# Hybrid layer: state-space branch and attention branch, gated merge, layer norm

A Trainium2 kernel in Tile, and a series of changes to it. Each change is traced through the code, then its result is given.

The kernel projects the tokens with split `hi`/`lo` float32r weights in `dense`, three 384-column chunks per call, and evacuates each PSUM chunk through ScalarE or VectorE. While these projections run, a generator held by `Flow` issues the other work of the branch: `group` for the state-space heads, then `pair` for two attention heads at a time, following a timed `plan`. Each pair leaves five closing steps (`s_out`, `norms`, `norm_rows`, `normed`, `store`) in `lazy["after"]`, and the next pair's plan calls them through `last(i)`. Tile adds the semaphores and gives slots by tag, and the attention loop runs under `tc.manual_schedule()`, so where a slot's last reader and the slot's next writer are on one engine, the reader has to be issued before the writer. Branch outputs go to DRAM tiles such as `ym_d` and `ya_d`, which the merge at the end loads, gates, projects and normalises.

## The inputs

The reference program's inputs, by name, type and shape:

~~~text
x_prompt: float32 [1, 1024, 1024]
x_sample: float32 [8, 16, 1024]
cache_k: float32 [1, 8, 1024, 16, 64]
cache_v: float32 [1, 8, 1024, 16, 64]
cache_logf: float32 [1, 8, 1024, 16]
state_ssm: float32 [1, 8, 32, 64, 128]
state_conv: float32 [1, 8, 3, 4096]
w_in: float32 [1, 1024, 12336]
conv_w: float32 [1, 4, 4096]
conv_b: float32 [1, 4096]
dt_bias: float32 [1, 32]
a_log: float32 [1, 32]
d_skip: float32 [1, 32]
mnorm_w: float32 [1, 2048]
b_f: float32 [1, 16]
b_merge: float32 [1, 2048]
w_br_m: float32 [1, 2048, 1024]
w_br_a: float32 [1, 1024, 1024]
w_out: float32 [1, 1024, 1024]
ln_g: float32 [1, 1024]
ln_b: float32 [1, 1024]
~~~

## The kernel

This version passes the check below. Parts that the changes do not touch are left out, as marked.

~~~python
from contextlib import ExitStack
import numpy as np
import concourse.bacc as bacc
import concourse.bass as bass
import concourse.tile as tile
from concourse import mybir
from concourse._compat import with_exitstack
from concourse.bass_utils import run_bass_kernel_spmd
F32 = mybir.dt.float32
F32R = mybir.dt.float32r
BF16 = mybir.dt.bfloat16
AF = mybir.ActivationFunctionType
ALU = mybir.AluOpType
PSUM = bass.MemoryType.PSUM
DRAM = bass.MemoryType.DRAM
P = 128
D = 1024
KT = 8
SEQ = 1024
NB = 8
NS = 8
T = SEQ + P
CW = 384
NCH = 3
PAD = 3
SW = 19
EPS = 1e-5
DN_ALPHA = 2.0 ** 0.25
BIG = 1.0e30
QSCALE = -0.125
GATES_SSD = 4
GATES_FOX = 4
Z0, XS0, B0, C0, DT0 = 0, 2048, 4096, 5120, 6144
Q0, K0, V0, F0, G0, MM0, MA0 = 6176, 7200, 8224, 9248, 9264, 10288, 11312
GROUP_ORDER = ("z0", "x0", "x1", "z1", "b", "c")
def in_tiles():
    order = []
    for g in range(8):
        at = {"z0": Z0 + 256 * g, "z1": Z0 + 256 * g + 128, "x0": XS0 + 256 * g, "x1": XS0 + 256 * g + 128,
              "b": B0 + 128 * g, "c": C0 + 128 * g}
        order += [(at[n], 0.5 if n[0] == "z" else None) for n in GROUP_ORDER]
    gates = [(MM0 + 128 * j, 0.5) for j in range(8)] + [(MA0 + 128 * j, 0.5) for j in range(8)]
    order += gates[:GATES_SSD]
    for hp in range(8):
        if hp:
            order.append(gates[GATES_SSD + hp - 1])
        order += [(G0 + 128 * hp, 0.5), (Q0 + 128 * hp, QSCALE), (K0 + 128 * hp, None)]
    return order + gates[GATES_SSD + 7:]
def conv_order():
    return [ct for g in range(8) for ct in (2 * g, 2 * g + 1, 16 + g, 24 + g)]
CONST_COLS = {}
# ... lines 52 to 73 left out
def masks():
    i = np.arange(P)
    st, t = i // 16, i % 16
    b4, q = i // 32, i % 16
    out = []
    for half in range(2):
        out.append(~((st[None, :] == (4 * half + b4)[:, None]) & (t[None, :] <= q[:, None])))
    out.append(i[:, None] > i[None, :])
    return np.ascontiguousarray(np.stack([np.where(m, BIG, 0.0) for m in out], 1).astype(np.float32))
class Flow:
    def __init__(self):
        self.gen, self.wait, self.later = None, 0.0, []
    def spend(self, ticks):
        self.wait -= ticks
    def start(self, gen):
        self.drain()
        self.gen, self.wait = gen, 1.0
    def step(self):
        try:
            ticks = next(self.gen)
            self.wait += ticks
        except StopIteration:
            self.gen = None
    def tick(self):
        for item in self.later[:]:
            item[0] -= 1
            if item[0] <= 0:
                self.later.remove(item)
                item[1]()
        self.wait -= 1.0
        while self.gen is not None and self.wait <= 0:
            self.step()
    def after(self, ticks, fn):
        self.later.append([ticks, fn])
    def drain(self):
        while self.gen is not None:
            self.step()
        while self.later:
            self.later.pop(0)[1]()
@with_exitstack
def trunk_step(ctx: ExitStack, tc: tile.TileContext, I, O):
    nc = tc.nc
    ve, ac, po, te, sy = nc.vector, nc.scalar, nc.gpsimd, nc.tensor, nc.sync
    dr = ctx.enter_context(tc.tile_pool(name="dr", bufs=1, space=DRAM))
    ps = ctx.enter_context(tc.tile_pool(name="ps", bufs=1, space=PSUM))
    tp_stack = ExitStack()
    pt_pool = dict.fromkeys("tyu", tp_stack.enter_context(tc.tile_pool(name="pst", bufs=1, space=PSUM)))
    cp = ctx.enter_context(tc.tile_pool(name="cp", bufs=1))
    wp = ctx.enter_context(tc.tile_pool(name="wp", bufs=2))
    flow = Flow()
    lazy = {}
    def pt(tag, name):
        return pt_pool.get(tag, ps).tile([P, 512], F32, tag=tag, name=name, bufs=lazy.get("bufs", {}).get(tag, 2))
    banks = ["d"]
    def bank(name):
        banks.append(banks.pop(0))
        return pt(banks[-1], name)
    def ch(c):
        return slice(c * CW, (c + 1) * CW)
    ym_d = dr.tile([16, P, T], F32, name="ym_d")
    ya_d = dr.tile([8, P, T], F32, name="ya_d")
    ss_d = dr.tile([8, T], F32, name="ss_d")
    rs_d = dr.tile([8, T], F32, name="rs_d")
    mn_d = dr.tile([8, 4, 2, 256], F32, name="mn_d")
    cs_d = dr.tile([P, SEQ + P], F32, name="cs_d")
    up_d = dr.tile([8, P, 768], F32, name="up_d")
    ac_d = dr.tile([32, T], F32, name="ac_d")
    rc_d = dr.tile([8, 4, 2, 256], F32, name="rc_d")
    gate_d = dr.tile([16, P, T], F32, name="gate_d")
    v_d = dr.tile([9, P, D], F32, name="v_d")
    ident = cp.tile([P, P], F32, name="ident")
    ident_bf = cp.tile([P, P], BF16, name="ident_bf")
    ckt = cp.tile([P, 8, 16], F32, name="ckt")
    dcol = cp.tile([P, 16], F32, name="dcol")
    mcol = cp.tile([P, 16], F32, name="mcol")
    bcol = cp.tile([P, 16], F32, name="bcol")
    epst = cp.tile([P, 1], F32, name="epst")
# ... lines 151 to 154 left out
    def fetch():
        if todo:
            src, scale, cols = todo.pop(0)
            i = count[0]
            count[0] += 1
            raw = wp.tile([P, 1024], F32, tag="wr", name=f"wr{i}", bufs=1)
            sy.dma_start(raw[:, :cols], src)
            raws.append((i, raw, scale, cols))
    def split(more=True):
# ... lines 164 to 166 left out
        hi = wp.tile([P, 1024], F32R, tag="wh", name=f"wh{i}")
        lo = wp.tile([P, 1024], F32R, tag="wl", name=f"wl{i}")
        with tc.high_priority(6000):
            if scale is None:
                ac.copy(hi[:, :cols], raw[:, :cols])
                lazy.get("sub", po).tensor_tensor(lo[:, :cols], raw[:, :cols], hi[:, :cols].bitcast(F32), ALU.subtract)
            else:
                ac.mul(hi[:, :cols], raw[:, :cols], scale)
                ve.scalar_tensor_tensor(lo[:, :cols], raw[:, :cols], scale, hi[:, :cols].bitcast(F32),
# ... lines 176 to 179 left out
    def next_w():
        w = ready.pop(0)
        split()
        return w
# ... lines 184 to 194 left out
    xp = ctx.enter_context(tc.tile_pool(name="xp", bufs=1))
    def x_slots(name):
        return [(xp.tile([P, KT, CW], F32R, tag=f"xhi{c}", name=f"{name}h{c}"),
                 xp.tile([P, KT, CW], F32R, tag=f"xlo{c}", name=f"{name}l{c}")) for c in range(NCH)]
    def dense(rhs, evac):
        hi, lo = next_w()
        for c in range(NCH):
            d = bank(f"d{count[0]}_{c}")[:, :CW]
            passes(d, KT, lambda k: (hi[:, k * P:(k + 1) * P], lo[:, k * P:(k + 1) * P]),
                   lambda k: (rhs[c][0][:, k, :], rhs[c][1][:, k, :]), lambda: evac(c, d))
    X = x_slots("x")
    ssd_stack = ExitStack()
    s1 = ssd_stack.enter_context(tc.tile_pool(name="s1", bufs=1))
    nacum = s1.tile([P, 9, 32], F32, name="nacum")
    wdt = s1.tile([P, 9, 32], F32, name="wdt")
    dtm = s1.tile([P, 9, 32], F32, name="dtm")
    ea = s1.tile([P, 8, 32], F32, name="ea")
    eas = s1.tile([P, 8, 32], F32, name="eas")
    xac = s1.tile([P, 32], F32, name="xac")
    ones = s1.tile([P, 32], F32, name="ones")
    cw = s1.tile([P, 32, 4], F32, name="cw")
    cb = s1.tile([P, 32], F32, name="cb")
    ncol = I["const"].shape[1]
    cst = s1.tile([P, ncol], F32, name="cst")
    ceo = s1.tile([P, 2, 4, 2, 16], F32, name="ceo")
    def C(n):
        at, w = CONST_COLS[n]
        return cst[:, at:at + w]
    pro_stack = ExitStack()
    pp = pro_stack.enter_context(tc.tile_pool(name="pp", bufs=1, side="right"))
    dbf = pp.tile([P, 48], F32, name="dbf")
    alog = pp.tile([P, 32], F32, name="alog")
    dsk = pp.tile([P, 32], F32, name="dsk")
    clf = pp.tile([P, 8, P], F32, name="clf")
    sfx = pp.tile([P, SEQ + 1], F32, name="sfx")
    nsf = pp.tile([P, SEQ], F32, name="nsf")
    catm = pp.tile([P, 9, 48], F32, name="catm")
    ff = pp.tile([16, P], F32, name="ff")
    pre = pp.tile([P, 8, 16], F32, name="pre")
    acf = pp.tile([32, T], F32, name="acf")
    cpro = pp.tile([P, I["const2"].shape[1]], F32, name="cpro")
    fones = pp.tile([P, P], F32, name="fones")
    v_stack = ExitStack()
    vp = v_stack.enter_context(tc.tile_pool(name="vp", bufs=1))
    wv = [(vp.tile([P, D], F32R, name=f"vh{k}"), vp.tile([P, D], F32R, name=f"vl{k}")) for k in range(KT)]
    def CP(n):
        at, w = CONST_COLS[n]
        return cpro[:, at:at + w]
    def load_x(c, k, n):
        ks = slice(k, k + n)
        xr = vp.tile([P, 2, CW], F32, tag="xr", name=f"xr{c}_{k}", bufs=3)
        sy.dma_start(xr[:, 0:n], I["xT"][c][:, ks, :])
        ac.copy(X[c][0][:, ks, :], xr[:, 0:n])
        ve.tensor_tensor(X[c][1][:, ks, :], xr[:, 0:n], X[c][0][:, ks, :].bitcast(F32), ALU.subtract)
    def load_wv(k, n):
        ns = slice(512 * n, 512 * n + 512)
        raw = vp.tile([P, 512], F32, tag="wvr", name=f"wvr{k}_{n}", bufs=4)
        sy.dma_start(raw[:], I["wv"][k][:, ns])
        ac.copy(wv[k][0][:, ns], raw[:])
        ve.tensor_tensor(wv[k][1][:, ns], raw[:], wv[k][0][:, ns].bitcast(F32), ALU.subtract)
    def by_tokens(d, b, k, wh, wl):
        c, js = b // 3, slice(b % 3 * P, b % 3 * P + P)
        xh, xl = X[c][0][:, k, js], X[c][1][:, k, js]
        te.matmul(d, xh, wh, start=(k == 0), stop=False)
        te.matmul(d, xh, wl, start=False, stop=False)
        te.matmul(d, xl, wh, start=False, stop=(k == KT - 1))
    def value_product(d, b, n, k):
        ns = slice(512 * n, 512 * n + 512)
        by_tokens(d[:], b, k, wv[k][0][:, ns], wv[k][1][:, ns])
    def value_out(d, b, n):
        ns = slice(512 * n, 512 * n + 512)
        vf = vp.tile([P, 512], F32, tag="vf", name=f"vf{b}_{n}", bufs=3)
        ac.copy(vf[:], d[:])
        sy.dma_start(O["v"][b][:, ns], vf[:])
        sy.dma_start(v_d[b][:, ns], vf[:])
    with tc.manual_schedule():
# ... lines 271 to 283 left out
        wd = vp.tile([P, KT, 2, 48], F32R, name="wd")
        raw = vp.tile([P, 512], F32, tag="wvr", name="wdr", bufs=4)[:, :KT * 48]
# ... lines 286 to 302 left out
        def narrow():
            for c in range(NCH):
# ... lines 305 to 309 left out
                t = vp.tile([P, 2, CW], F32, tag="xr", name=f"dt{c}", bufs=3)[:96, 0, :]
# ... lines 311 to 322 left out
        u = pp.tile([P, 9, 48], F32, name="u")
# ... lines 324 to 337 left out
    spa = ssd_stack.enter_context(tc.tile_pool(name="spa", bufs=1, reuse_waits="tile"))
    def tables():
# ... lines 340 to 352 left out
        e, s, s2, pl = (pp.tile([P, W9], F32, name=n) for n in ("e", "s", "s2", "pl"))
# ... lines 354 to 401 left out
        ma = pp.tile([P, 8, 32], F32, name="ma")
# ... lines 403 to 432 left out
    def conv_dense(ct, name, sconv, nconv):
        out, raws_ = [], []
        def evac(c, d):
            raw = spa.tile([P, PAD + 256 + 8 * SW], F32, tag="raw", name=f"raw{name}_{c}", bufs=5)
            acc = spa.tile([P, CW], F32, tag="acc", name=f"acc{name}_{c}", bufs=16)
# ... lines 438 to 462 left out
    def silu_dense(pool, tag, name, bufs, whole=None):
        out = []
        def evac(c, d):
            if whole is None:
                z = pool.tile([P, CW], F32, tag=tag, name=f"{name}_{c}", bufs=bufs)[:]
            else:
                z = whole[:, ch(c)]
            ac.activation(z, d, AF.Tanh)
            ve.scalar_tensor_tensor(z, z, 1.0, d, ALU.add, ALU.mult)
            out.append(z)
        dense(X, evac)
        return out
    def group_dense(g):
        sconv = spa.tile([P, 4, 24], F32, tag="sconv", name=f"sconv{g}", bufs=2)
        nconv = spa.tile([P, 4, 27], F32, tag="nconv", name=f"nconv{g}", bufs=2)
# ... lines 478 to 488 left out
    def group(g, r):
        sp = lazy["spb"]
        xs, z, Bf, Cf = [r["x0"], r["x1"]], [r["z0"], r["z1"]], r["b"], r["c"]
        s0 = sp.tile([P, 8, 256], F32, tag="s0", name=f"s0_{g}", bufs=1)
        sy.dma_start(s0[:], I["state_ssm"][g])
        hs = slice(4 * g, 4 * g + 4)
        Y = 2.25
        st = {"S": None}
        xdt, wx, bt, Sb, mm, ces, yps, cbms = {}, {}, {}, {}, {}, {}, {}, {}
        sqs = sp.tile([P, 3, CW], F32, tag="sqs", name=f"sqs{g}", bufs=1)
        def transp(b):
# ... lines 500 to 504 left out
            xdt[b] = sp.tile([P, 4, 64], F32, tag="xdt", name=f"xdt{g}_{b}", bufs=4)
            wx[b] = sp.tile([P, 4, 64], F32, tag="wx", name=f"wx{g}_{b}", bufs=4)
            bt[b] = sp.tile([P, P], F32, tag="bt", name=f"bt{g}_{b}", bufs=3)
# ... lines 508 to 513 left out
            parts = sp.tile([P, 768], F32R, tag="parts", name=f"parts{g}", bufs=1)
# ... lines 515 to 521 left out
        def stack():
            stk = sp.tile([112, 4, 384], F32R, tag="stk", name=f"stk{g}", bufs=1)
            src = up_d[g].rearrange("(q i t) c -> i t q c", q=4, i=2)
            for i in range(2):
                for r, (b0, w0) in enumerate(((0, 256), (0, 512), (128, 256))):
                    rows_ = slice(64 * i + 16 * r, 64 * i + 16 * r + 16)
                    sy.dma_start(stk[rows_, :, 0:128].bitcast(F32), src[i][:, :, b0:b0 + 128])
                    sy.dma_start(stk[rows_, :, 128:384].bitcast(F32), src[i][:, :, w0:w0 + 256])
            return stk
        def cbt(c):
# ... lines 532 to 535 left out
            cbm = sp.tile([P, 3, P], F32, tag="cbm", name=f"cbm{g}_{c}", bufs=2)
# ... lines 537 to 542 left out
        def states(c):
# ... lines 544 to 551 left out
            for b, dv in zip(blks, dS):
                Sb[b] = S = st["S"]
                Sn = sp.tile([P, 4, 64], F32, tag="S", name=f"S{g}_{b}", bufs=4)
                if S is None:
                    ac.copy(Sn[:], dv)
                else:
                    po.tensor_tensor(Sn[:], S[:], ea[:, b, hs][:, :, None].to_broadcast([P, 4, 64]), ALU.mult)
                    ve.tensor_tensor(Sn[:], Sn[:], dv, ALU.add)
                st["S"] = Sn
        def rows(c, i):
            for e in range(2):
                h = 4 * g + 2 * i + e
                ce = sp.tile([P, CW], F32, tag="ce", name=f"ce{c}_{h}", bufs=4)
                sy.dma_start(ce[:], ac_d[h:h + 1, ch(c)].to_broadcast([P, CW]))
                ces[c, 2 * i + e] = ce
        def decay(c, i):
            w = CW if c < 2 else 256
            for e in range(2):
                h = 4 * g + 2 * i + e
                m = sp.tile([P, 3, P], F32, tag="m", name=f"m{c}_{h}", bufs=4)
# ... lines 572 to 578 left out
                ve.tensor_tensor(m[:], m[:], cbms[c][:], ALU.mult)
                po.tensor_tensor(ce[:, :w], ce[:, :w], Cf[c][:, :w], ALU.mult)
                mm[c, 2 * i + e] = m
        def readout(c, i):
# ... lines 583 to 596 left out
            yt = sp.tile([P, CW], F32, tag="yt", name=f"yt{g}_{c}_{i}", bufs=2)
            ve.scalar_tensor_tensor(yt[:], xs[i][c][:], dcol[:, 2 * g + i:2 * g + i + 1], yp[:, :CW],
                                    ALU.mult, ALU.add)
            zc = z[i][c]
            po.tensor_tensor(zc, zc, yt[:], ALU.mult)
            sy.dma_start(ym_d[2 * g + i][:, ch(c)], zc)
            if i == 0:
                ac.activation(sqs[:, c, :], zc, AF.Square)
            else:
                ac.activation(yt[:], zc, AF.Square)
                po.tensor_tensor(sqs[:, c, :], sqs[:, c, :], yt[:], ALU.add)
        def sample_out():
            cv = Cf[2][:, 256:].rearrange("p (j i w) -> p j i w", j=4, i=2)
            for i in range(2):
                po.tensor_copy(ceo[:, i, :, i, :], cv[:, :, i, :])
            yo = pt("u", f"yo{g}")
            for i in range(2):
# ... lines 614 to 617 left out
            yos = sp.tile([P, 4, 64], F32, tag="yos", name=f"yos{g}", bufs=1)
# ... lines 619 to 621 left out
        def sample_decay(q):
            sv = s0[:].rearrange("p b (h d) -> p b h d", h=4)
            for bb in range(2 * q, 2 * q + 2):
                po.tensor_tensor(sv[:, bb], sv[:, bb],
                                 eas[:, bb, hs][:, :, None].to_broadcast([P, 4, 64]), ALU.mult)
        def sample_state(h, i, stk):
            sv = s0[:].rearrange("p (h q i) c -> p h i q c", h=2, i=2)
            up = pt("ut"[i], f"up{g}_{h}_{i}")
            rows_ = slice(64 * i, 64 * i + 48)
            for q in range(2):
                te.matmul(up[:, 256 * q:256 * q + 256], stk[rows_, 2 * h + q, 0:128],
                          stk[rows_, 2 * h + q, 128:384], start=True, stop=True)
            part = sv[:, h, i]
            ve.tensor_tensor(part, part, up[:].rearrange("p (q c) -> p q c", q=2), ALU.add)
# ... lines 636 to 670 left out
        sy.dma_start(O["ssm_p"][g], st["S"][:])
        pss = pt("y" if g < 7 else "t", f"ss{g}")
        for c in range(NCH):
            te.matmul(pss[32 * c:32 * c + 32, :CW], ones[:], sqs[:, c, :], start=True, stop=True)
        srow = sp.tile([P, CW], F32, tag="yt", name=f"srow{g}", bufs=2)
# ... lines 676 to 678 left out
    def gate_dense(j, pool, tag, bufs):
        def evac(c, d):
            t = pool.tile([P, CW], F32, tag=tag, name=f"gate{j}_{c}", bufs=bufs)
            ac.activation(t[:], d, AF.Tanh, bias=bcol[:, j:j + 1])
            sy.dma_start(gate_d[j][:, ch(c)], t[:])
        dense(X, evac)
    def halves(c):
        n = CW if c < 2 else 256
        return slice(0, n), slice(c * CW, c * CW + n)
    def gate_and_q(hp):
        fp = lazy["f0"] if hp % 2 == 0 else lazy["fp"]
        r = {}
        gs = r["gs"] = (fp if hp % 2 == 0 else lazy["fq"]).tile([P, T], F32, tag="gs", name=f"gs{hp}", bufs=1)
        silu_dense(fp, None, None, None, whole=gs)
        qh = r["qh"] = fp.tile([P, SEQ], F32R, tag="qh", name=f"qh{hp}", bufs=1)
        ql = r["ql"] = fp.tile([P, SEQ], F32R, tag="ql", name=f"ql{hp}", bufs=1)
        qbd = r["qbd"] = fp.tile([P, 8, 2, 16], F32, tag="qbd", name=f"qbd{hp}", bufs=1)
        po.memset(qbd[:], 0.0)
        def evac_q(c, d):
            a, b = halves(c)
            ac.copy(qh[:, b], d[:, a])
            ve.tensor_tensor(ql[:, b], d[:, a], qh[:, b].bitcast(F32), ALU.subtract)
            if c == 2:
                for e in range(2):
                    hr = slice(64 * e, 64 * e + 64)
                    ac.copy(qbd[hr, :, e, :], d[hr, 256:].rearrange("p (b w) -> p b w", w=16))
        dense(X, evac_q)
        return r
    def keys(hp, r):
        fp = lazy["fp"]
        kh = r["kh"] = fp.tile([P, SEQ], F32R, tag="kh", name=f"kh{hp}", bufs=1)
        kl = r["kl"] = fp.tile([P, SEQ], F32R, tag="kl", name=f"kl{hp}", bufs=1)
        knew = r["knew"] = fp.tile([P, P], F32, tag="knew", name=f"knew{hp}", bufs=2)
        def evac_k(c, d):
            a, b = halves(c)
            kf = fp.tile([P, CW], F32, tag="kv1", name=f"kf{hp}_{c}", bufs=3)
            ac.copy(kf[:], d)
            sy.dma_start(O["k"][hp][:, ch(c)], kf[:])
            if c == 2:
                po.tensor_copy(knew[:], kf[:, 256:])
            ac.copy(kh[:, b], d[:, a])
            ve.tensor_tensor(kl[:, b], d[:, a], kh[:, b].bitcast(F32), ALU.subtract)
        dense(X, evac_k)
        return r
    kvs = []
    EXT = {"b": 64, "a": 64, "c": 96}
    def load(what, hp, half, i):
        if hp < 8:
            t = lazy["fp"].tile([P, 4, 512], F32, tag="kv", name=f"{what}c{hp}_{half}_{i}", bufs=3)
            ac.dma_start(t[:], I["cache_" + what][hp, half, i])
            kvs.append(t)
    def pair(hp, r):
        fp, fq = lazy["fp"], lazy["fq"]
        X_ = mybir.AxisListType.X
        gs, qh, ql, qbd, kh, kl, knew = (r[n] for n in ("gs", "qh", "ql", "qbd", "kh", "kl", "knew"))
        vt = fp.tile([P, 9, P], F32, tag="vt", name=f"vt{hp}", bufs=1)
        S, mb, ext = {}, {}, lazy["ext"]
        diag = mask_bf[:, 2:3, :].to_broadcast([P, 2, P])
        def load_vt():
            sy.dma_start(vt[:], v_d[:, :, P * hp:P * hp + P].rearrange("b p d -> p b d"))
        def rows_of(j):
            if j == 0:
                S[0] = S[1, "t"][:, :, 4:6, :]
                return
            tag, n = ("st6", 6) if j == 2 else ("st8", 8)
            t = S[j, "t"] = fp.tile([P, 2, n, 256], F32, tag=tag, name=f"st{hp}_{j}", bufs=1)
            S[j] = t[:, :, 0:2 * j + 2, :]
        def scores(j, i):
            if i == 0:
                rows_of(j)
            last = i == j
            if last:
                po.memset(S[j][:, :, 2 * i + 1, 0:P], BIG)
            ps2 = lazy["sp2"].tile([P, 2, 512], F32, tag="s2", name=f"s{hp}_{j}_{i}", bufs=2)
            for x in range(2):
                ks = slice((2 * i + x) * P, (2 * i + x + 1) * P)
                q0 = P if last and x else 0
                qs = slice(256 * j + q0, 256 * j + 256)
                for at, (kk, qq) in enumerate(((kh, qh), (kh, ql), (kl, qh))):
# ... lines 758 to 761 left out
            for x in range(2):
                kb, q0 = 2 * i + x, P if last and x else 0
                for e in range(2):
                    ac.activation(S[j][:, e, kb, q0:], ps2[:, e, 256 * x + q0:256 * x + 256], AF.Identity,
                                  bias=ckt[:, kb, 2 * hp + e:2 * hp + e + 1])
                if last:
                    w = S[j][:, :, kb, q0:q0 + P]
                    po.tensor_tensor(w, w, diag, ALU.add)
        def least(j, i):
            if i == 0:
                S[j, "f"] = fp.tile([P, 2, 2, 256], F32, tag="fold", name=f"fm{hp}_{j}", bufs=1)
# ... lines 773 to 775 left out
            if i:
                f = f.rearrange("p k e q -> p e k q")
                ve.tensor_tensor(f, S[j][:, :, 0:2, :] if i == 1 else f, S[j][:, :, 2 * i:2 * i + 2, :], ALU.min)
            if i == j:
                a, b = (S[0][:, :, 0, :], S[0][:, :, 1, :]) if j == 0 else (S[j, "f"][:, 0], S[j, "f"][:, 1])
                ve.tensor_tensor(S[j, "f"][:, 0], a, b, ALU.min)
        def turn(f, out, op, name):
            t = fp.tile([P, 512], F32, tag="turn", name=f"t{name}", bufs=1)
            ve.transpose(t[:], f)
            ve.tensor_reduce(out, t[:].rearrange("p (b k) -> p b k", k=32), X_, op)
        def across(at, m, op, name):
            tp = pt("u" if name == "ma_" else "y", f"ac{name}{hp}")
            te.transpose(tp[:, :P], ext[:], ident[:])
            row = fq.tile([P, 32], F32, tag="row", name=f"row{name}{hp}", bufs=2)
            rs = slice(at, at + m)
            ve.tensor_reduce(row[rs, :], tp[rs, :P].rearrange("p (g q) -> p q g", g=4), X_, op)
            return row[rs, :]
        def mins(j, at, unit):
            c0 = EXT[unit] + 16 * at
            turn(S[j, "f"][:, 0].rearrange("p e q -> p (e q)"), ext[:, c0:c0 + 16], ALU.min, f"m{hp}_{j}")
        def share(unit, js):
            n, j0 = len(js), js[0]
            row = across(EXT[unit], 16 * n, ALU.min, f"m{unit}_")
            sy.dma_start(mn_d[hp, j0:j0 + n].rearrange("j e (b q) -> (j e b) q", q=32), row)
            t = fp.tile([P, 2 if unit == "a" else 1, 2, 256], F32, tag="mb" if unit == "b" else "mb2",
                        name=f"mb{hp}_{unit}", bufs=1)
            sy.dma_start(t[:, 0:n], mn_d[hp, j0:j0 + n].rearrange("j e q -> (j e q)")[None].to_broadcast([P, 512 * n]))
            for i, j in enumerate(js):
                mb[j] = t[:, i]
        def less(j, part, parts):
            n = 2 * j + 2
            k0, k1 = n * part // parts, n * (part + 1) // parts
            w = S[j][:, :, k0:k1, :]
            ve.tensor_tensor(w, w, mb[j][:, :, None, :].to_broadcast([P, 2, k1 - k0, 256]), ALU.subtract)
        def weights(j, part, parts):
            n = 2 * j + 2
            w = S[j][:, :, n * part // parts:n * (part + 1) // parts, :]
            ac.activation(w, w, AF.Exp, scale=-1.0)
        def values(*js):
            o = pt("u", f"o{hp}_{js[0]}")
            for at, j in reversed(list(enumerate(js))):
                n = 2 * j + 2
                for kb in range(n):
                    q0 = P if kb == n - 1 else 0
                    for e in range(2):
                        te.matmul(o[64 * e:64 * e + 64, 256 * at + q0:256 * at + 256],
                                  vt[:, kb, 64 * e:64 * e + 64], S[j][:, e, kb, q0:256],
                                  start=(kb == 0), stop=(kb == n - 1))
            qs = slice(256 * js[0], 256 * js[0] + 256 * len(js))
            ve.tensor_tensor(gs[:, qs], gs[:, qs], o[:, :256 * len(js)], ALU.mult)
        def fold(j):
            s, n = S[j], j + 1
            while n > 1:
                h = 2 * (n // 2)
                ve.tensor_tensor(s[:, :, 0:h, :], s[:, :, 0:h, :], s[:, :, 2 * n - h:2 * n, :], ALU.add)
                n -= h // 2
            f = S[j, "f"] = fp.tile([P, 2, 2, 256], F32, tag="fold", name=f"fs{hp}_{j}", bufs=1)
            ve.tensor_tensor(f[:, 0], s[:, :, 0, :], s[:, :, 1, :], ALU.add)
        def sums(j):
            fold(j)
            turn(S[j, "f"][:, 0].rearrange("p e q -> p (e q)"), ext[:, 16 * j:16 * j + 16], ALU.add, f"s{hp}_{j}")
        def turned(prob, name):
            PT = fp.tile([P, 9, P], F32, tag="PT", name=f"PT{name}", bufs=1)
            tp = lazy["sp2"].tile([P, 8, P], F32, tag="s2", name=f"tp{name}", bufs=2)
            tn = pt("y", f"tn{name}")
            for b in range(9):
                te.transpose(tp[:, b, :] if b < 8 else tn[:, :P], prob[:, b * P:(b + 1) * P], ident[:])
            ac.copy(PT[:, 0:8, :], tp[:])
            ac.copy(PT[:, 8, :], tn[:, :P])
            return PT
        st = {}
        biases = {}
        def s_bias(half):
            r0 = hp * 16 + half * 8
            t = biases[half] = fq.tile([P, T], F32, tag="sbias", name=f"sb{hp}_{half}", bufs=1)
            ac.dma_start(t[:], cs_d[r0:r0 + 8, None, :].to_broadcast([8, 16, T]))
        def s_scores(half):
            prob = fp.tile([P, T], F32, tag="prob", name=f"ps{hp}_{half}", bufs=1)
            mn = fp.tile([P, 4], F32, tag="mn", name=f"mns{hp}_{half}", bufs=2)
            sums = fp.tile([P, 1], F32, tag="ssum", name=f"ssum{hp}_{half}", bufs=2)
            old = lazy["sp2"].tile([P, 2, 512], F32, tag="s2", name=f"ss{hp}_{half}", bufs=2)
# ... lines 857 to 865 left out
            for j in range(4):
                te.matmul(new[32 * j:32 * j + 32, :P], qls[j], knew[:], start=False, stop=True)
            for at, (ks, src) in enumerate(((slice(0, SEQ), old[:].rearrange("p i k -> p (i k)")),
                                            (slice(SEQ, T), new[:, :P]))):
                ve.tensor_tensor_reduce(prob[:, ks], src, biases[half][:, ks], scale=1.0, scalar=3.0e38,
                                        op0=ALU.add, op1=ALU.min, accum_out=mn[:, at:at + 1])
            ve.tensor_tensor(mn[:, 3:4], mn[:, 0:1], mn[:, 1:2], ALU.min)
            st[half] = dict(prob=prob, sums=sums, mn=mn)
        def s_weights(half):
            s = st[half]
            ac.activation(s["prob"][:], s["prob"][:], AF.Exp, bias=s["mn"][:, 3:4], scale=-1.0, accum_out=s["sums"][:])
        def s_values(half, part):
# ... lines 878 to 881 left out
            for kb in range(4 * part, (4, 9)[part]):
                for j in range(4):
                    rhs = vc[:, j, (kb % 4) * P:(kb % 4) * P + P] if kb < 8 else vt[:, 8, :]
                    te.matmul(s["o"][32 * j:32 * j + 32, :P], s["PT"][:, kb, 32 * j:32 * j + 32], rhs,
                              start=(kb == 0), stop=(kb == 8))
        def s_norm(half):
            s = st[half]
            ve.reciprocal(s["sums"][:], s["sums"][:])
            s["os"] = fq.tile([P, P], F32, tag="os", name=f"os{hp}_{half}", bufs=1)
            ve.tensor_scalar(s["os"][:], s["o"][:, :P], s["sums"][:, 0:1], None, ALU.mult)
        def s_out(half):
            tp = pt("u", f"sot{hp}_{half}")
            te.transpose(tp[:, :P], st[half]["os"][:], ident[:])
            tv = tp[:, :P].rearrange("p (b e q) -> p b e q", b=4, e=2)
            gv = gs[:, SEQ + 64 * half:SEQ + 64 * half + 64].rearrange("p (b q) -> p b q", b=4)
            for e in range(2):
                hr = slice(64 * e, 64 * e + 64)
                ve.tensor_tensor(gv[hr], gv[hr], tv[hr, :, e, :], ALU.mult)
        def turn_s(half):
            st[half]["PT"] = turned(st[half]["prob"], f"s{hp}_{half}")
        def norms():
            row = across(0, 64, ALU.add, "s")
            ve.reciprocal(row, row)
            sy.dma_start(rc_d[hp].rearrange("j e (b q) -> (j e b) q", q=32), row)
        def norm_rows():
            rb = S["rb"] = fq.tile([P, 4, 256], F32, tag="rb", name=f"rb{hp}", bufs=1)
            for e in range(2):
                sy.dma_start(rb[64 * e:64 * e + 64], rc_d[hp][:, e, :][None].to_broadcast([64, 4, 256]))
        def normed():
            po.tensor_tensor(gs[:, :SEQ], gs[:, :SEQ], S["rb"][:].rearrange("p j q -> p (j q)"), ALU.mult)
        def store():
            ac.dma_start(ya_d[hp], gs[:])
        before = lazy.pop("after", None)
        lazy["after"] = (lambda: s_out(1), norms, norm_rows, normed, store)
        def last(i):
            if before:
                before[i]()
        plan = [
            (0.0, 2.6, (scores, 3, 0), (scores, 3, 1), (least, 3, 0), (s_bias, 0)),
            (2.0, 0.0, (load_vt,)),
            (3.2, 0.2, (last, 0)),
            (5.0, 0.2, (last, 1)),
            (5.4, 0.0, (least, 3, 1)),
            (6.0, 2.4, (scores, 3, 2), (scores, 3, 3)),
            (8.0, 0.0, (last, 2)),
            (9.4, 0.0, (least, 3, 2)),
            (11.0, 0.0, (least, 3, 3), (mins, 3, 0, "b")),
            (12.0, 2.6, (scores, 2, 0), (scores, 2, 1), (last, 3)),
            (15.4, 0.0, (least, 2, 0), (least, 2, 1)),
            (18.6, 0.2, (share, "b", (3,)), (last, 4)),
            (20.0, 3.4, (scores, 2, 2), (s_scores, 0)),
            (23.0, 0.0, (least, 2, 2), (mins, 2, 0, "c")),
            (25.5, 0.0, (load, "v", hp, 0, 1)),
            (27.1, 0.0, (s_weights, 0)),
            (30.3, 0.2, (share, "c", (2,)), (less, 3, 0, 4), (less, 3, 1, 4)),
            (31.1, 0.0, (weights, 3, 0, 4), (less, 3, 2, 4), (less, 3, 3, 4)),
            (31.9, 0.0, (weights, 3, 1, 4)),
            (32.7, 1.2, (turn_s, 0)),
            (33.3, 0.0, (weights, 3, 2, 4)),
            (34.7, 0.0, (weights, 3, 3, 4)),
            (35.4, 0.0, (less, 2, 0, 3), (less, 2, 1, 3), (less, 2, 2, 3)),
            (35.8, 8.0, (values, 3), (sums, 3), (s_values, 0, 0), (s_values, 0, 1), (s_norm, 0)),
            (37.2, 0.0, (weights, 2, 0, 3), (load, "k", hp, 1, 0)),
            (38.4, 0.0, (weights, 2, 1, 3)),
            (39.8, 0.0, (weights, 2, 2, 3), (load, "k", hp, 1, 1), (s_bias, 1)),
            (45.7, 4.4, (values, 2), (scores, 1, 0), (scores, 1, 1), (least, 1, 0)),
            (46.0, 0.0, (load, "v", hp, 1, 0)),
            (49.4, 0.0, (least, 1, 1), (mins, 1, 1, "a")),
            (51.8, 0.8, (scores, 0, 0)),
            (53.0, 0.0, (least, 0, 0), (mins, 0, 0, "a")),
            (54.2, 2.6, (s_scores, 1)),
            (61.7, 0.2, (share, "a", (0, 1))),
            (62.1, 0.0, (s_weights, 1)),
            (62.6, 0.0, (load, "v", hp, 1, 1)),
            (63.8, 0.2, (sums, 2), (s_out, 0)),
            (66.4, 1.2, (turn_s, 1)),
            (68.2, 0.0, (less, 1, 0, 2), (less, 1, 1, 2), (less, 0, 0, 1)),
            (69.0, 0.0, (weights, 1, 0, 2), (load, "k", hp + 1, 0, 0)),
            (70.4, 0.0, (weights, 1, 1, 2)),
            (71.8, 0.0, (weights, 0, 0, 1)),
            (74.8, 7.4, (values, 0, 1), (sums, 1), (s_values, 1, 0), (s_values, 1, 1), (sums, 0), (s_norm, 1), (load, "k", hp + 1, 0, 1)),
            (81.0, 0.0, (load, "v", hp + 1, 0, 0)),
            (83.0, 0.0),
        ]
# ... lines 966 to 973 left out
    TICK = 1.04
# ... lines 975 to 979 left out
    lazy["f0"] = fox_stack.enter_context(tc.tile_pool(name="f0", bufs=1, side="right", reuse_waits="tile"))
    lazy["spb"] = ssd_stack.enter_context(tc.tile_pool(name="spb", bufs=1, reuse_waits="tile"))
# ... lines 982 to 984 left out
    flow.start(group(7, r))
    for j in range(GATES_SSD):
        gate_dense(j, spa, "z", 9)
    r = gate_and_q(0)
    flow.drain()
    ssd_stack.close()
    tp_stack.close()
    def rms():
        ssr = lazy["fp"].tile([P, CW], F32, tag="kv1", name="ssr", bufs=3)[:, 0:72]
        sy.dma_start(ssr, ss_d[:].rearrange("g t -> (g t)").rearrange("(p j) -> p j", p=P))
        ac.activation(ssr, ssr, AF.Sqrt, bias=epst[:], scale=1.0 / 256)
        ve.reciprocal(ssr, ssr)
        sy.dma_start(rs_d[:].rearrange("g t -> (g t)").rearrange("(p j) -> p j", p=P), ssr)
    lazy["rms"] = rms
    ps_stack = ExitStack()
    lazy["sp2"] = pt_pool["y"] = pt_pool["u"] = ps_stack.enter_context(tc.tile_pool(name="sp2", bufs=1, space=PSUM, reuse_waits="tile"))
    lazy["bufs"] = dict(y=1, u=1)
    lazy["sub"] = ve
    lazy["fq"] = fq = fox_stack.enter_context(tc.tile_pool(name="fq", bufs=1, side="right", reuse_waits="tile"))
    fp_stack = ExitStack()
    lazy["fp"] = fp = fp_stack.enter_context(tc.tile_pool(name="fp", bufs=1, reuse_waits="tile"))
    load("k", 0, 0, 0)
    load("k", 0, 0, 1)
    load("v", 0, 0, 0)
    mask_bf = fp.tile([P, 3, P], BF16, name="mask_bf")
    mk = fq.tile([P, 3, P], F32, tag="sbias", name="mk", bufs=1)
    lazy["ext"] = fq.tile([P, P], F32, name="ext")
    po.memset(lazy["ext"][:], 0.0)
    sy.dma_start(mk[:], I["masks"])
    po.tensor_copy(mask_bf[:], mk[:])
    with tc.manual_schedule():
        r = keys(0, r)
        for hp in range(1, 8):
            flow.start(pair(hp - 1, r))
            gate_dense(GATES_SSD + hp - 1, fp, "kv1", 3)
            r = keys(hp, gate_and_q(hp))
        flow.start(pair(7, r))
        for j in range(GATES_SSD + 7, GATES_SSD + 7 + GATES_FOX):
            gate_dense(j, fp, "kv1", 3)
        flow.drain()
    fp_stack.close()
    mg = ExitStack()
    m2 = ExitStack()
    mp = m2.enter_context(tc.tile_pool(name="mp", bufs=1, reuse_waits="tile"))
    accp = mg.enter_context(tc.tile_pool(name="accp", bufs=1, reuse_waits="tile"))
    acc = accp.tile([P, 8, T], F32, name="acc")
    ma_stack = ExitStack()
    ap = ma_stack.enter_context(tc.tile_pool(name="ap", bufs=1, reuse_waits="tile"))
    def load_rows(src_y, kts, slots, norm, first=(mp, "rsb"), early=1, delay=0, pace=3):
        rb, ys, kts = {}, {}, list(kts)
        def send(kt):
            ys[kt] = mp.tile([P, T], F32, tag="yr", name=f"yr{norm}{kt}", bufs=4)
            sy.dma_start(ys[kt][:], src_y[kt])
            g = kt // 2
            if norm and g not in rb:
                pool, tag = (mp, "rsb") if rb else first
                rb[g] = pool.tile([P, T], F32, tag=tag, name=f"rsb{kt}", bufs=1)
                sy.dma_start(rb[g][:], rs_d[g:g + 1, :].to_broadcast([P, T]))
        for kt in kts[:early]:
            send(kt)
        yield delay
        for i, kt in enumerate(kts):
# ... lines 1047 to 1049 left out
            if norm:
                ve.scalar_tensor_tensor(y[:], y[:], mcol[:, kt:kt + 1], rb[kt // 2][:], ALU.mult, ALU.mult)
            for c in range(NCH):
                h, l = slots[c][0][:, i, :], slots[c][1][:, i, :]
# ... lines 1054 to 1056 left out
    def a_slots(name):
        return [(ap.tile([P, 4, CW], F32R, tag=f"ahi{c}", name=f"{name}h{c}"),
                 ap.tile([P, 4, CW], F32R, tag=f"alo{c}", name=f"{name}l{c}")) for c in range(NCH)]
    def quarter(slots, evac):
        for u in range(4):
            wh, wl = next_w()
            for jj in range(2):
                for c in range(NCH):
                    d = bank(f"dq{count[0]}_{jj}_{c}")[:, :CW]
                    at = jj * 512
                    passes(d, 4, lambda k: (wh[:, at + k * P:at + k * P + P], wl[:, at + k * P:at + k * P + P]),
                           lambda k: (slots[c][0][:, k, :], slots[c][1][:, k, :]),
                           lambda: evac(2 * u + jj, c, d))
    def whole(slots, evac):
        for j in range(8):
            dense(slots, lambda c, d: evac(j, c, d))
    A0 = a_slots("ya0")
    with tc.manual_schedule():
        flow.start(load_rows(ym_d, range(0, 4), A0, 1, (lazy["f0"], "gs"), 4, 5, 2))
        flow.step()
        after = lazy.pop("after")
# ... lines 1078 to 1083 left out
    pt_pool.update(dict.fromkeys("tyu", ctx.enter_context(
        tc.tile_pool(name="psm", bufs=1, space=PSUM, reuse_waits="tile"))))
# ... lines 1086 to 1092 left out
    fox_stack.close()
    lazy["sub"] = po
    flow.drain()
    A1 = a_slots("ya1")
    flow.start(load_rows(ym_d, range(12, 16), A1, 1))
    whole(B0s, lambda j, c, d: ve.tensor_tensor(acc[:, j, ch(c)], acc[:, j, ch(c)], d, ALU.add))
    flow.drain()
    gt = {}
    def gate_in(j, c):
        t = mp.tile([P, CW], F32, tag="gt", name=f"g{j}_{c}", bufs=4)
        sy.dma_start(t[:], gate_d[j][:, ch(c)])
        return t
    def evac_m(j, c, d):
        a = acc[:, j, ch(c)]
        t = gate_in(j, c)
        ve.tensor_tensor(a, a, d, ALU.add)
        ve.scalar_tensor_tensor(a, t[:], 1.0, a, ALU.add, ALU.mult)
# ... lines 1110 to 1113 left out
    def evac_a(j, c, d):
        a = acc[:, j, ch(c)]
        t = gate_in(8 + j, c)
        ve.scalar_tensor_tensor(t[:], t[:], 1.0, d, ALU.add, ALU.mult)
        po.tensor_tensor(a, a, t[:], ALU.add)
    ma_stack.close()
    op = mg.enter_context(tc.tile_pool(name="op", bufs=1, reuse_waits="tile"))
    wo = []
    def load_wo():
        for k in range(2, 8):
            raw = op.tile([P, 1024], F32, tag="wor", name=f"wor{k}", bufs=2)
            hi = op.tile([P, 1024], F32R, name=f"woh{k}")
            lo = op.tile([P, 1024], F32R, name=f"wol{k}")
# ... lines 1127 to 1132 left out
    flow.start(load_wo())
    whole(B1s, evac_a)
    flow.drain()
    last_w = ready.pop(0)
# ... lines 1137 to 1139 left out
    gb = xp.tile([P, 2, D], F32, tag="xhi2", name="gb")
    sy.dma_start(gb[:, 0, :], I["ln_g"].to_broadcast([P, D]))
    sy.dma_start(gb[:, 1, :], I["ln_b"].to_broadcast([P, D]))
    for c in range(NCH):
        uh = xp.tile([P, 8, CW], F32R, tag=f"xhi{c % 2}", name=f"uh{c}")
        ul = xp.tile([P, 8, CW], F32R, tag=f"xlo{c % 2}", name=f"ul{c}")
        xr = xp.tile([P, 3, D], F32, tag="xlo2", name=f"xres{c}")
        sy.dma_start(xr[:], I["xt"][3 * c * P:(3 * c + 3) * P].rearrange("(j p) d -> p j d", p=P))
        for k in range(8):
            ac.copy(uh[:, k, :], acc[:, k, ch(c)])
            ve.tensor_tensor(ul[:, k, :], acc[:, k, ch(c)], uh[:, k, :].bitcast(F32), ALU.subtract)
        blocks = [(j, n) for j in range(3) for n in range(2 if 3 * c + j < 8 else 4)]
        width = {j: 512 if 3 * c + j < 8 else 256 for j in range(3)}
        ds = {}
# ... lines 1154 to 1167 left out
        for j in range(3):
            b, w = 3 * c + j, width[j]
            r = mp.tile([P, T], F32, tag="yr", name=f"r{b}", bufs=4)
            st = op.tile([P, 4, 6], F32, tag="st", name=f"st{b}", bufs=2)
            mv = op.tile([P, 4], F32, tag="mv", name=f"mv{b}", bufs=2)
# ... lines 1173 to 1189 left out
def host_inputs(a):
    f = {k: np.asarray(v) for k, v in a.items()}
    c = np.ascontiguousarray
    I = {}
# ... lines 1194 to 1197 left out
    def cols(m, at, n=P):
        return m[:, at:at + n].reshape(-1, P, n).transpose(1, 0, 2).reshape(P, -1)
# ... lines 1200 to 1202 left out
    def quarter(m):
        return [np.concatenate([cols(m, P * (2 * u)), cols(m, P * (2 * u + 1))], 1) for u in range(4)]
    def half(m):
        return [cols(m, P * j) for j in range(8)]
# ... lines 1207 to 1230 left out
OUTS = {"y": (T, D), "k": (8, P, T), "v": (9, P, D), "logf": (P, 9, 16), "ssm_p": (8, P, 256),
# ... lines 1232 to 1235 left out
    def heads(m):
        m = m.reshape(8, 2, 64, T).transpose(3, 0, 1, 2).reshape(T, 16, 64)
        return c(m[:SEQ][None, None]), c(m[SEQ:].reshape(1, 8, 16, 16, 64))
# ... lines 1239 to 1250 left out
def kernel(**inputs):
    arrays = host_inputs(inputs)
    nc = bacc.Bacc("TRN2", target_bir_lowering=False, num_devices=1, dynamic_dma_scratch_size=1024)
    I = {n: nc.dram_tensor(f"in_{n}", a.shape, mybir.dt.from_np(a.dtype), kind="ExternalInput").ap()
         for n, a in arrays.items()}
    O = {n: nc.dram_tensor(f"out_{n}", s, F32, kind="ExternalOutput").ap() for n, s in OUTS.items()}
# ... lines 1257 to 1261 left out
~~~

## The check

Each version is built for the chip and then run in the instruction-level simulator with its race detector on. The run must end, and the outputs must be finite and agree with the reference within bounds. A version can fail by a data race (a PSUM bank conflict among them), a semaphore race, a deadlock, NaN or inf, wrong values, a read of memory that it has not written, or a refusal by the build. The simulator fills memory that was never written with NaN and refuses most reads of bytes that still belong to an earlier tile. Tile gives a tile its slot at its first write; tiles of one tag take their slots in the order in which the code first writes them, while other ready work may be reordered; a deadlock over slots is found when the kernel is built.

## Change 1, to the kernel above

~~~diff
--- before.py
+++ after.py
@@ -937,7 +937,7 @@
             (31.1, 0.0, (weights, 3, 0, 4), (less, 3, 2, 4), (less, 3, 3, 4)),
             (31.9, 0.0, (weights, 3, 1, 4)),
             (32.7, 1.2, (turn_s, 0)),
-            (33.3, 0.0, (weights, 3, 2, 4)),
+            (33.3, 0.0, (weights, 3, 2, 4), (last, 4)),
             (34.7, 0.0, (weights, 3, 3, 4)),
             (35.4, 0.0, (less, 2, 0, 3), (less, 2, 1, 3), (less, 2, 2, 3)),
             (35.8, 8.0, (values, 3), (sums, 3), (s_values, 0, 0), (s_values, 0, 1), (s_norm, 0)),
~~~

The plan in `pair` gains a second `(last, 4)` entry at 33.3, beside the one at 18.6, so the earlier pair's `store` closure is called once more. Two things are to be checked: whether the earlier pair's `gs` tile still owns its slot wherever `store` reads it, and whether every write of `ya_d[hp]` carries the finished `gs` and lands before the merge loads that row.

Even pairs take `gs` from pool `f0`, `bufs=1`, so pairs 0 and 2 share one slot. During `pair(1)` the loop issues `gate_dense`, pair 2's `silu_dense`, its query `dense` and its key `dense`: 12 chunks against a plan of 83.0, about 6.9 each. Pair 2's `gs` is first written after the fourth chunk, near 27.7, by `ac.activation(z, d, AF.Tanh)`. The store at 18.6 precedes that write; the added one at 33.3 follows it.

The Tanh waits for the slot of pair 0's `gs`, whose last reader is now the second `ac.dma_start(ya_d[hp], gs[:])`. That store stands behind the Tanh on ACT, which takes its instructions in order, so each waits for the other. Everything behind stops too: the unread chunks keep both `d` banks, and the `weights` of j = 3 never run, so `st8` is not freed for j = 1.

At the second place, `normed` at 12.0 precedes both stores, so both would carry finished values. The second store is never reached: the slots deadlock.

Verdict: it deadlocks.

Result: the version deadlocked.

~~~text
DeadlockException: Deadlock detected!
Tile st1_1_11841 (needed by I-11859, InstMemset from kernel.py::751) is waiting for a slot of tag 'st8' of pool 'fp' (bufs=1); all of that tag's slots are held by st1_3_11344.
Tile gs2_11563 (needed by I-11646, InstActivation from kernel.py::470) is waiting for a slot of tag 'gs' of pool 'f0' (bufs=1); all of that tag's slots are held by gs0_10000.
Tile d63_2_11688 (needed by I-11689, InstMatmult from kernel.py::188) is waiting for a slot of tag 'd' of pool 'ps' (bufs=2); all of that tag's slots are held by d63_0_11570, d63_1_11649.
If the tiles on a line above must be live at the same time, raise bufs= for their tag or give some of them another tag.
  line 1257, in kernel: with tile.TileContext(nc) as tc:
~~~

## Change 2, to the kernel above

~~~diff
--- before.py
+++ after.py
@@ -44,7 +44,7 @@
     for hp in range(8):
         if hp:
             order.append(gates[GATES_SSD + hp - 1])
-        order += [(G0 + 128 * hp, 0.5), (Q0 + 128 * hp, QSCALE), (K0 + 128 * hp, None)]
+        order += [(Q0 + 128 * hp, QSCALE), (G0 + 128 * hp, 0.5), (K0 + 128 * hp, None)]
     return order + gates[GATES_SSD + 7:]
 def conv_order():
     return [ct for g in range(8) for ct in (2 * g, 2 * g + 1, 16 + g, 24 + g)]
@@ -685,11 +685,9 @@
     def halves(c):
         n = CW if c < 2 else 256
         return slice(0, n), slice(c * CW, c * CW + n)
-    def gate_and_q(hp):
+    def q_and_gate(hp):
         fp = lazy["f0"] if hp % 2 == 0 else lazy["fp"]
         r = {}
-        gs = r["gs"] = (fp if hp % 2 == 0 else lazy["fq"]).tile([P, T], F32, tag="gs", name=f"gs{hp}", bufs=1)
-        silu_dense(fp, None, None, None, whole=gs)
         qh = r["qh"] = fp.tile([P, SEQ], F32R, tag="qh", name=f"qh{hp}", bufs=1)
         ql = r["ql"] = fp.tile([P, SEQ], F32R, tag="ql", name=f"ql{hp}", bufs=1)
         qbd = r["qbd"] = fp.tile([P, 8, 2, 16], F32, tag="qbd", name=f"qbd{hp}", bufs=1)
@@ -703,6 +701,8 @@
                     hr = slice(64 * e, 64 * e + 64)
                     ac.copy(qbd[hr, :, e, :], d[hr, 256:].rearrange("p (b w) -> p b w", w=16))
         dense(X, evac_q)
+        gs = r["gs"] = (fp if hp % 2 == 0 else lazy["fq"]).tile([P, T], F32, tag="gs", name=f"gs{hp}", bufs=1)
+        silu_dense(fp, None, None, None, whole=gs)
         return r
     def keys(hp, r):
         fp = lazy["fp"]
@@ -908,7 +908,7 @@
             for e in range(2):
                 sy.dma_start(rb[64 * e:64 * e + 64], rc_d[hp][:, e, :][None].to_broadcast([64, 4, 256]))
         def normed():
-            po.tensor_tensor(gs[:, :SEQ], gs[:, :SEQ], S["rb"][:].rearrange("p j q -> p (j q)"), ALU.mult)
+            ve.tensor_tensor(gs[:, :SEQ], gs[:, :SEQ], S["rb"][:].rearrange("p j q -> p (j q)"), ALU.mult)
         def store():
             ac.dma_start(ya_d[hp], gs[:])
         before = lazy.pop("after", None)
@@ -917,27 +917,27 @@
             if before:
                 before[i]()
         plan = [
-            (0.0, 2.6, (scores, 3, 0), (scores, 3, 1), (least, 3, 0), (s_bias, 0)),
-            (2.0, 0.0, (load_vt,)),
+            (0.0, 2.6, (scores, 3, 0), (scores, 3, 1), (least, 3, 0)),
             (3.2, 0.2, (last, 0)),
             (5.0, 0.2, (last, 1)),
             (5.4, 0.0, (least, 3, 1)),
             (6.0, 2.4, (scores, 3, 2), (scores, 3, 3)),
             (8.0, 0.0, (last, 2)),
+            (9.0, 0.0, (s_bias, 0)),
             (9.4, 0.0, (least, 3, 2)),
             (11.0, 0.0, (least, 3, 3), (mins, 3, 0, "b")),
-            (12.0, 2.6, (scores, 2, 0), (scores, 2, 1), (last, 3)),
-            (15.4, 0.0, (least, 2, 0), (least, 2, 1)),
-            (18.6, 0.2, (share, "b", (3,)), (last, 4)),
+            (12.0, 2.6, (scores, 2, 0), (scores, 2, 1)),
+            (15.4, 0.0, (least, 2, 0), (least, 2, 1), (last, 3)),
+            (18.6, 0.2, (share, "b", (3,))),
             (20.0, 3.4, (scores, 2, 2), (s_scores, 0)),
             (23.0, 0.0, (least, 2, 2), (mins, 2, 0, "c")),
-            (25.5, 0.0, (load, "v", hp, 0, 1)),
+            (25.5, 0.0, (load, "v", hp, 0, 1), (load_vt,)),
             (27.1, 0.0, (s_weights, 0)),
             (30.3, 0.2, (share, "c", (2,)), (less, 3, 0, 4), (less, 3, 1, 4)),
             (31.1, 0.0, (weights, 3, 0, 4), (less, 3, 2, 4), (less, 3, 3, 4)),
             (31.9, 0.0, (weights, 3, 1, 4)),
             (32.7, 1.2, (turn_s, 0)),
-            (33.3, 0.0, (weights, 3, 2, 4)),
+            (33.3, 0.0, (weights, 3, 2, 4), (last, 4)),
             (34.7, 0.0, (weights, 3, 3, 4)),
             (35.4, 0.0, (less, 2, 0, 3), (less, 2, 1, 3), (less, 2, 2, 3)),
             (35.8, 8.0, (values, 3), (sums, 3), (s_values, 0, 0), (s_values, 0, 1), (s_norm, 0)),
@@ -947,10 +947,10 @@
             (45.7, 4.4, (values, 2), (scores, 1, 0), (scores, 1, 1), (least, 1, 0)),
             (46.0, 0.0, (load, "v", hp, 1, 0)),
             (49.4, 0.0, (least, 1, 1), (mins, 1, 1, "a")),
-            (51.8, 0.8, (scores, 0, 0)),
-            (53.0, 0.0, (least, 0, 0), (mins, 0, 0, "a")),
-            (54.2, 2.6, (s_scores, 1)),
-            (61.7, 0.2, (share, "a", (0, 1))),
+            (53.8, 0.8, (scores, 0, 0)),
+            (54.6, 0.0, (least, 0, 0), (mins, 0, 0, "a")),
+            (55.4, 2.6, (s_scores, 1)),
+            (62.0, 0.2, (share, "a", (0, 1))),
             (62.1, 0.0, (s_weights, 1)),
             (62.6, 0.0, (load, "v", hp, 1, 1)),
             (63.8, 0.2, (sums, 2), (s_out, 0)),
@@ -985,7 +985,7 @@
     flow.start(group(7, r))
     for j in range(GATES_SSD):
         gate_dense(j, spa, "z", 9)
-    r = gate_and_q(0)
+    r = q_and_gate(0)
     flow.drain()
     ssd_stack.close()
     tp_stack.close()
@@ -1017,7 +1017,7 @@
         for hp in range(1, 8):
             flow.start(pair(hp - 1, r))
             gate_dense(GATES_SSD + hp - 1, fp, "kv1", 3)
-            r = keys(hp, gate_and_q(hp))
+            r = keys(hp, q_and_gate(hp))
         flow.start(pair(7, r))
         for j in range(GATES_SSD + 7, GATES_SSD + 7 + GATES_FOX):
             gate_dense(j, fp, "kv1", 3)
~~~

The query tile is now projected before the gate in `in_tiles` and `q_and_gate`, `normed` moves to `ve`, and several plan entries, among them `load_vt`, `s_bias` and `(last, 4)`, move later. Two things are to be checked: whether the weight order matches the order of the `dense` calls, and whether the earlier pair's `store` reads `gs` before the next same-parity `gs` is first written.

For each `hp`, `in_tiles` now lists `gates[GATES_SSD + hp - 1]` when `hp` is nonzero, then the `Q0`, `G0` and `K0` tiles. The calls are `gate_dense`, the `dense(X, evac_q)` of `q_and_gate`, its `silu_dense`, and the `dense` of `keys`. `next_w` pops one weight per `dense`, and each tuple carries its column with its own scale, so `QSCALE` stays with the queries and 0.5 with the gate. The two orders agree.

Four calls of three chunks share a plan of 83.0, about 6.9 a chunk. The gate is the third call, so the next same-parity `gs` is first written after the seventh chunk, near 48.4. `(last, 3)` runs `normed` at 15.4, behind the `norms` at 5.0 and the `rb` load at 8.0 that it waits for, and `(last, 4)` runs `store` at 33.3; Tile makes that DMA wait for the multiplication on `ve`. The slot's last reader is therefore issued before its next writer. `load_vt` at 25.5 precedes the first readers of `vt` at 35.8, and `s_bias(0)` at 9.0 precedes `s_scores(0)` at 20.0.

Verdict: it passes the check.

Result: the version passed the check.

## Change 3, on top of change 2

~~~diff
--- before.py
+++ after.py
@@ -928,10 +928,10 @@
             (11.0, 0.0, (least, 3, 3), (mins, 3, 0, "b")),
             (12.0, 2.6, (scores, 2, 0), (scores, 2, 1)),
             (15.4, 0.0, (least, 2, 0), (least, 2, 1), (last, 3)),
-            (18.6, 0.2, (share, "b", (3,))),
+            (18.6, 0.2, (share, "b", (3,)), (load_vt,)),
             (20.0, 3.4, (scores, 2, 2), (s_scores, 0)),
             (23.0, 0.0, (least, 2, 2), (mins, 2, 0, "c")),
-            (25.5, 0.0, (load, "v", hp, 0, 1), (load_vt,)),
+            (25.5, 0.0, (load, "v", hp, 0, 1)),
             (27.1, 0.0, (s_weights, 0)),
             (30.3, 0.2, (share, "c", (2,)), (less, 3, 0, 4), (less, 3, 1, 4)),
             (31.1, 0.0, (weights, 3, 0, 4), (less, 3, 2, 4), (less, 3, 3, 4)),
@@ -947,10 +947,10 @@
             (45.7, 4.4, (values, 2), (scores, 1, 0), (scores, 1, 1), (least, 1, 0)),
             (46.0, 0.0, (load, "v", hp, 1, 0)),
             (49.4, 0.0, (least, 1, 1), (mins, 1, 1, "a")),
-            (53.8, 0.8, (scores, 0, 0)),
-            (54.6, 0.0, (least, 0, 0), (mins, 0, 0, "a")),
-            (55.4, 2.6, (s_scores, 1)),
-            (62.0, 0.2, (share, "a", (0, 1))),
+            (51.8, 0.8, (scores, 0, 0)),
+            (53.0, 0.0, (least, 0, 0), (mins, 0, 0, "a")),
+            (54.2, 2.6, (s_scores, 1)),
+            (61.7, 0.2, (share, "a", (0, 1))),
             (62.1, 0.0, (s_weights, 1)),
             (62.6, 0.0, (load, "v", hp, 1, 1)),
             (63.8, 0.2, (sums, 2), (s_out, 0)),
~~~

`load_vt` moves from 25.5 to 18.6, and the entries from `(scores, 0, 0)` to `(share, "a", (0, 1))` move slightly earlier, in the same order. Two things are to be checked: whether the earlier pair's last reads of `vt` precede the new `load_vt`, and whether `s_scores(1)` finds its bias, keys and PSUM slots available at its new time.

`vt` has one slot in `fp`, and its readers are `values` and `s_values`. The last of a pair stand at 74.8: `(values, 0, 1)` and `(s_values, 1, 1)`. `flow.start` drains that plan before the next one begins, so these matmuls are issued ahead of the load at 18.6, and Tile holds the DMA until they release the slot. The new tile's first readers are at 35.8, behind the load.

`s_scores(1)` stands at 54.2. `(s_bias, 1)` at 39.8 refills the single `sbias` slot, which `s_scores(0)` read at 20.0. The keys of half 1 are requested at 37.2 and 39.8, after `s_values` used up half 0's value tiles at 35.8; with the value load at 46.0 that makes three `kv` tiles for three slots. Each `s2` tile is read out inside the call that writes it: `ac.activation` in `scores`, `ve.tensor_tensor_reduce` in `s_scores`, `ac.copy` in `turned`. So `scores(0, 0)` at 51.8 keeps no PSUM slot, and `s_scores(1)` gets its own.

Verdict: it passes the check.

Result: the version passed the check.

## Change 4, on top of change 3

~~~diff
--- before.py
+++ after.py
@@ -917,7 +917,8 @@
             if before:
                 before[i]()
         plan = [
-            (0.0, 2.6, (scores, 3, 0), (scores, 3, 1), (least, 3, 0)),
+            (0.0, 2.6, (scores, 3, 0), (scores, 3, 1), (least, 3, 0), (s_bias, 0)),
+            (2.0, 0.0, (load_vt,)),
             (3.2, 0.2, (last, 0)),
             (5.0, 0.2, (last, 1)),
             (5.4, 0.0, (least, 3, 1)),
@@ -928,10 +929,10 @@
             (11.0, 0.0, (least, 3, 3), (mins, 3, 0, "b")),
             (12.0, 2.6, (scores, 2, 0), (scores, 2, 1)),
             (15.4, 0.0, (least, 2, 0), (least, 2, 1), (last, 3)),
-            (18.6, 0.2, (share, "b", (3,)), (load_vt,)),
+            (18.6, 0.2, (share, "b", (3,))),
             (20.0, 3.4, (scores, 2, 2), (s_scores, 0)),
             (23.0, 0.0, (least, 2, 2), (mins, 2, 0, "c")),
-            (25.5, 0.0, (load, "v", hp, 0, 1)),
+            (25.5, 0.0, (load, "v", hp, 0, 1), (load_vt,)),
             (27.1, 0.0, (s_weights, 0)),
             (30.3, 0.2, (share, "c", (2,)), (less, 3, 0, 4), (less, 3, 1, 4)),
             (31.1, 0.0, (weights, 3, 0, 4), (less, 3, 2, 4), (less, 3, 3, 4)),
~~~

The plan gains `(s_bias, 0)` at 0.0 and `(load_vt,)` at 2.0, keeps `(s_bias, 0)` at 9.0, and moves the other `load_vt` from 18.6 to 25.5. Two things are to be checked: whether the second `sbias` tile can take the single slot from the first and be the one `s_scores(0)` reads, and whether no read of `vt` falls between its two loads.

Each call of `s_bias(0)` makes a new tile of tag `sbias`, `bufs=1`. The first, at 0.0, takes the slot after the earlier pair's `s_scores(1)`, which belongs to a plan that `flow.start` has drained. The entries between 0.0 and 9.0 are `load_vt`, `last`, `least` and `scores`, and none reads `biases[0]`. The first tile's only access is its own `ac.dma_start`, so it is released when that transfer completes. For the slot, the second DMA waits only for one issued before it, which closes no circle. The second call rebinds `biases[half]`, and `s_scores(0)` at 20.0 reads that tile, filled from the same rows of `cs_d`.

`vt` is made once per `pair`, so both calls of `load_vt` write one tile with the same columns of `v_d`. The Trainium skill's page "DMA: Bandwidth & Descriptors" says a shared queue does not order two DMAs; Tile's write-after-write dependence supplies the wait. The readers `values` and `s_values` first appear at 35.8, after 2.0 and 25.5, so they wait for the second load and see complete data.

Verdict: it passes the check.

Result: the version passed the check.

## Change 5, to the kernel above

~~~diff
--- before.py
+++ after.py
@@ -947,10 +947,10 @@
             (45.7, 4.4, (values, 2), (scores, 1, 0), (scores, 1, 1), (least, 1, 0)),
             (46.0, 0.0, (load, "v", hp, 1, 0)),
             (49.4, 0.0, (least, 1, 1), (mins, 1, 1, "a")),
-            (51.8, 0.8, (scores, 0, 0)),
-            (53.0, 0.0, (least, 0, 0), (mins, 0, 0, "a")),
-            (54.2, 2.6, (s_scores, 1)),
-            (61.7, 0.2, (share, "a", (0, 1))),
+            (53.8, 0.8, (scores, 0, 0)),
+            (54.6, 0.0, (least, 0, 0), (mins, 0, 0, "a")),
+            (55.4, 2.6, (s_scores, 1)),
+            (62.0, 0.2, (share, "a", (0, 1))),
             (62.1, 0.0, (s_weights, 1)),
             (62.6, 0.0, (load, "v", hp, 1, 1)),
             (63.8, 0.2, (sums, 2), (s_out, 0)),
~~~

Four plan entries, `(scores, 0, 0)`, its `least` and `mins`, `(s_scores, 1)` and `(share, "a", (0, 1))`, move later by 0.3 to 2.0, in the same order. Two things are to be checked: whether `scores(0, 0)` reads `kh` and `kl` before the next `keys` writes their slots, and whether `s_scores(1)` releases its `kv` tiles before the load at 62.6 needs one.

`kh` and `kl` have one slot each in `fp`. The next pair's `keys` is the fourth `dense` of the loop body; twelve chunks against 83.0 give about 6.9 each, so `ac.copy(kh[:, b], d[:, a])` first runs after the tenth chunk, near 69.2. The `scores` entries read `kh` and `kl`, and the last of them is `(scores, 0, 0)`, now at 53.8. Its matmuls are issued before the new keys, whose first write waits only for earlier work. `s_scores(1)` at 55.4 reads `knew`, which has two slots.

Tag `kv` has three slots. Half 0's value tiles are used up at 35.8; the loads at 37.2, 39.8 and 46.0 then fill all three. `s_scores(1)` at 55.4 consumes the two key tiles, so the load at 62.6 waits on matmuls already issued, and two tiles are live. The load at 69.0 takes the third slot.

The consumers keep their order: `mins` at 49.4 and 54.6 precede `share` at 62.0, `s_scores(1)` precedes `s_weights(1)` at 62.1, and `less` follows at 68.2.

Verdict: it passes the check.

Result: the version passed the check.
